# Staged construction of the seven hidden operand forms in the second half's down projection, interleaved with the last up-projection products and with the second output half of each step

A Trainium2 kernel in Tile, reviewed for correctness before it was run.

## The reference

~~~python
import math
import jax, jax.numpy as jnp
from jax import lax
import numpy as np
D_MODEL = 1024
BATCH = 1
SEQ = 2048
DEPTH = 1
N_MIXERS = 4
D_FF = 4 * D_MODEL
RMS_EPS = 1e-6
CONV_KERNEL = 31
SHORT_CONV = 3
FOX_HEADS = 16
FOX_HEAD_DIM = D_MODEL // FOX_HEADS
Q_BLOCK = 128
GLA_HEADS = 4
GLA_DK = D_MODEL // 2
GLA_DV = D_MODEL
GLA_DK_HEAD = GLA_DK // GLA_HEADS
GLA_DV_HEAD = GLA_DV // GLA_HEADS
GLA_GATE_RANK = 16
GLA_TAU = 16.0
GLA_CHUNK = 64
kernel_name = "interleaved_conv_fox_gla_hybrid"
def _layers_of(m):
    return len(range(m, DEPTH, N_MIXERS))
def rms_norm(x, g):
    x32 = x.astype(jnp.float32)
    y = x32 * lax.rsqrt(jnp.mean(x32 * x32, axis=-1, keepdims=True) + RMS_EPS)
    return (y * g.astype(jnp.float32)).astype(x.dtype)
def layer_norm(x, g, b):
    x32 = x.astype(jnp.float32)
    mu = jnp.mean(x32, axis=-1, keepdims=True)
    xc = x32 - mu
    y = xc * lax.rsqrt(jnp.mean(xc * xc, axis=-1, keepdims=True) + RMS_EPS)
    return (y * g.astype(jnp.float32) + b.astype(jnp.float32)).astype(x.dtype)
def conformer_conv(x, w_in, b_in, conv_w, conv_b, ln_g, ln_b, w_out, b_out):
    a, g = jnp.split(x @ w_in + b_in, 2, axis=-1)
    h = a * jax.nn.sigmoid(g)
    h = lax.conv_general_dilated(
        h, conv_w[:, None, :].astype(h.dtype), window_strides=(1,),
        padding=[(CONV_KERNEL - 1, 0)],
        dimension_numbers=("NWC", "WIO", "NWC"),
        feature_group_count=D_MODEL) + conv_b
    h = jax.nn.silu(layer_norm(h, ln_g, ln_b))
    return h @ w_out + b_out
def short_gated_conv(x, w_in, conv_w, w_out):
    S = x.shape[1]
    gate_b, gate_c, h = jnp.split(x @ w_in, 3, axis=-1)
    u = gate_c * h
    up = jnp.pad(u, ((0, 0), (SHORT_CONV - 1, 0), (0, 0)))
    conv = conv_w[0] * up[:, 0:S]
    for k in range(1, SHORT_CONV):
        conv = conv + conv_w[k] * up[:, k:k + S]
    return (gate_b * conv) @ w_out
def forgetting_attention(x, w_qkv, q_g, k_g, w_f, b_f, w_out):
    Bsz, S, _ = x.shape
    q, k, v = jnp.split(x @ w_qkv, 3, axis=-1)
    heads = lambda t: t.reshape(Bsz, S, FOX_HEADS, FOX_HEAD_DIM).transpose(0, 2, 1, 3)
    q = rms_norm(heads(q), q_g)
    k = rms_norm(heads(k), k_g)
    v = heads(v)
    log_f = jax.nn.log_sigmoid((x @ w_f + b_f).astype(jnp.float32))
    c = jnp.cumsum(log_f, axis=1).transpose(0, 2, 1)
    n_blk = S // Q_BLOCK
    qb = q.reshape(Bsz, FOX_HEADS, n_blk, Q_BLOCK, FOX_HEAD_DIM).transpose(2, 0, 1, 3, 4)
    cb = c.reshape(Bsz, FOX_HEADS, n_blk, Q_BLOCK).transpose(2, 0, 1, 3)
    starts = jnp.arange(n_blk, dtype=jnp.int32) * Q_BLOCK
    key_pos = jnp.arange(S, dtype=jnp.int32)
    scale = FOX_HEAD_DIM ** -0.5
    def block(args):
        q_i, c_i, start = args
        s = jnp.einsum("bhqd,bhkd->bhqk", q_i, k).astype(jnp.float32) * scale
        s = s + c_i[..., :, None] - c[:, :, None, :]
        q_pos = start + jnp.arange(Q_BLOCK, dtype=jnp.int32)
        s = jnp.where(key_pos[None, :] <= q_pos[:, None], s, -jnp.inf)
        p = jax.nn.softmax(s, axis=-1)
        return jnp.einsum("bhqk,bhkd->bhqd", p.astype(v.dtype), v)
    o = lax.map(block, (qb, cb, starts))
    o = o.transpose(1, 0, 3, 2, 4).reshape(Bsz, S, D_MODEL)
    return o @ w_out
def gated_linear_attention(x, w_in, w_g1, w_g2, b_g, o_g, w_out):
    Bsz, S, _ = x.shape
    q, k, v, r = jnp.split(x @ w_in, [GLA_DK, 2 * GLA_DK, 2 * GLA_DK + GLA_DV], axis=-1)
    log_a = jax.nn.log_sigmoid(((x @ w_g1) @ w_g2 + b_g).astype(jnp.float32)) / GLA_TAU
    nc = S // GLA_CHUNK
    def chunks(t, dh):
        return t.astype(jnp.float32).reshape(Bsz, nc, GLA_CHUNK, GLA_HEADS, dh).transpose(1, 0, 3, 2, 4)
    qc = chunks(q, GLA_DK_HEAD) * (GLA_DK_HEAD ** -0.5)
    kc = chunks(k, GLA_DK_HEAD)
    vc = chunks(v, GLA_DV_HEAD)
    b = jnp.cumsum(chunks(log_a, GLA_DK_HEAD), axis=-2)
    b_last = b[..., -1:, :]
    q_t = qc * jnp.exp(b)
    k_t = kc * jnp.exp(-b)
    k_dec = kc * jnp.exp(b_last - b)
    causal = jnp.tril(jnp.ones((GLA_CHUNK, GLA_CHUNK), dtype=bool))
    att = jnp.where(causal, jnp.einsum("nbhtd,nbhsd->nbhts", q_t, k_t), 0.0)
    o_intra = jnp.einsum("nbhts,nbhse->nbhte", att, vc)
    def step(state, inp):
        q_i, kd_i, v_i, dl_i = inp
        o_i = jnp.einsum("bhtd,bhde->bhte", q_i, state)
        state = state * jnp.exp(dl_i)[..., None] + jnp.einsum("bhsd,bhse->bhde", kd_i, v_i)
        return state, o_i
    s0 = jnp.zeros((Bsz, GLA_HEADS, GLA_DK_HEAD, GLA_DV_HEAD), jnp.float32)
    _, o_inter = lax.scan(step, s0, (q_t, k_dec, vc, b_last[..., 0, :]))
    o = rms_norm(o_intra + o_inter, o_g)
    o = o.transpose(1, 0, 3, 2, 4).reshape(Bsz, S, GLA_DV).astype(x.dtype)
    return (o * jax.nn.silu(r)) @ w_out
def squared_relu_mlp(x, w1, w2):
    return jnp.square(jax.nn.relu(x @ w1)) @ w2
def setup_inputs(seed: int = 0) -> dict:
    key = jax.random.key(seed)
    ks = iter(jax.random.split(key, 40))
    f32 = jnp.float32
    def nrm(shape, scale):
        return jax.random.normal(next(ks), shape, f32) * scale
    def gain(shape):
        return 1.0 + nrm(shape, 0.05)
    nA, nB, nC, nD = (_layers_of(m) for m in range(N_MIXERS))
    D = D_MODEL
    return {
        "x": nrm((BATCH, SEQ, D), 1.0),
        "mix_norm": gain((DEPTH, D)),
        "mlp_norm": gain((DEPTH, D)),
        "mlp_w1": nrm((DEPTH, D, D_FF), D ** -0.5),
        "mlp_w2": nrm((DEPTH, D_FF, D), D_FF ** -0.5),
        "a_w_in": nrm((nA, D, 2 * D), D ** -0.5),
        "a_b_in": nrm((nA, 2 * D), 0.02),
        "a_conv_w": nrm((nA, CONV_KERNEL, D), CONV_KERNEL ** -0.5),
        "a_conv_b": nrm((nA, D), 0.02),
        "a_ln_g": gain((nA, D)),
        "a_ln_b": nrm((nA, D), 0.02),
        "a_w_out": nrm((nA, D, D), D ** -0.5),
        "a_b_out": nrm((nA, D), 0.02),
        "b_w_in": nrm((nB, D, 3 * D), D ** -0.5),
        "b_conv_w": nrm((nB, SHORT_CONV, D), SHORT_CONV ** -0.5),
        "b_w_out": nrm((nB, D, D), D ** -0.5),
        "c_w_qkv": nrm((nC, D, 3 * D), D ** -0.5),
        "c_q_norm": gain((nC, FOX_HEAD_DIM)),
        "c_k_norm": gain((nC, FOX_HEAD_DIM)),
        "c_w_f": nrm((nC, D, FOX_HEADS), 0.1 * D ** -0.5),
        "c_b_f": 2.0 + nrm((nC, FOX_HEADS), 1.0),
        "c_w_out": nrm((nC, D, D), D ** -0.5),
        "d_w_in": nrm((nD, D, 2 * GLA_DK + 2 * GLA_DV), D ** -0.5),
        "d_w_g1": nrm((nD, D, GLA_GATE_RANK), D ** -0.5),
        "d_w_g2": nrm((nD, GLA_GATE_RANK, GLA_DK), GLA_GATE_RANK ** -0.5),
        "d_b_g": nrm((nD, GLA_DK), 0.02),
        "d_o_norm": gain((nD, GLA_DV_HEAD)),
        "d_w_out": nrm((nD, GLA_DV, D), GLA_DV ** -0.5),
    }
def reference(x, mix_norm, mlp_norm, mlp_w1, mlp_w2,
              a_w_in, a_b_in, a_conv_w, a_conv_b, a_ln_g, a_ln_b, a_w_out, a_b_out,
              b_w_in, b_conv_w, b_w_out,
              c_w_qkv, c_q_norm, c_k_norm, c_w_f, c_b_f, c_w_out,
              d_w_in, d_w_g1, d_w_g2, d_b_g, d_o_norm, d_w_out):
    for i in range(DEPTH):
        m, j = i % N_MIXERS, i // N_MIXERS
        h = rms_norm(x, mix_norm[i])
        if m == 0:
            y = conformer_conv(h, a_w_in[j], a_b_in[j], a_conv_w[j], a_conv_b[j],
                               a_ln_g[j], a_ln_b[j], a_w_out[j], a_b_out[j])
        elif m == 1:
            y = short_gated_conv(h, b_w_in[j], b_conv_w[j], b_w_out[j])
        elif m == 2:
            y = forgetting_attention(h, c_w_qkv[j], c_q_norm[j], c_k_norm[j],
                                     c_w_f[j], c_b_f[j], c_w_out[j])
        else:
            y = gated_linear_attention(h, d_w_in[j], d_w_g1[j], d_w_g2[j], d_b_g[j],
                                       d_o_norm[j], d_w_out[j])
        x = x + y
        x = x + squared_relu_mlp(rms_norm(x, mlp_norm[i]), mlp_w1[i], mlp_w2[i])
    return x
_drawn_inputs = setup_inputs
def setup_inputs(seed=0):
    import zlib
    import numpy as np
    out = dict(_drawn_inputs(seed))
    spreads = {}
    factors = {'a_b_in': 4.834, 'a_conv_b': 2.802, 'a_ln_b': 5.095, 'a_b_out': 3.09}
    for name, (base, spread) in spreads.items():
        noise = np.random.default_rng([zlib.crc32(name.encode()), seed]).standard_normal(out[name].shape)
        drawn = base * np.exp(spread * noise) if base else spread * noise
        out[name] = __import__('jax').numpy.asarray(drawn.astype(out[name].dtype))
    for name, factor in factors.items():
        out[name] = (out[name] * factor).astype(out[name].dtype)
    return out
~~~

## The kernel before

This version passed the check below.

~~~python
from contextlib import ExitStack
import numpy as np
import concourse.bass as bass
import concourse.tile as tile
from concourse import mybir
from concourse._compat import with_exitstack
from concourse.masks import make_identity
F32 = mybir.dt.float32
F32R = mybir.dt.float32r
AF = mybir.ActivationFunctionType
ALU = mybir.AluOpType
PSUM = bass.MemoryType.PSUM
P = 128
D = 1024
S = 2048
F = 4096
TAPS = 31
HALO = TAPS - 1
EPS = 1e-6
T = 512
NB = S // T
KD = D // P
NF = F // P
G = 4
NG = NF // G
WAIT, GAP, LATE = 7, 9, 2
EARLY = 12
N_LD = {"in": 4, "out": 2}
START = ((8, 6), (18, 6))
HT = HALO + T
V_MIX, V_BIN, V_CB, V_LG, V_LB, V_BO, V_MLP = 0, 8, 24, 32, 40, 48, 56
NV = 64
@with_exitstack
def conformer_mlp(ctx: ExitStack, tc, xT, w_in, w_out, w1, w2, vecs, conv_w, outT):
    nc = tc.nc
    pool = lambda name, **k: ctx.enter_context(tc.tile_pool(name=name, **k))
    const = pool("const", bufs=1)
    dram = pool("dram", bufs=1, space=bass.MemoryType.DRAM)
    psl = pool("psl", bufs=1, space=PSUM)
    front = ctx.enter_context(ExitStack())
    acts = sb = front.enter_context(tc.tile_pool(name="sb", bufs=1))
    n_act, n_tmp = 2 * KD, 4
    psp = front.enter_context(tc.tile_pool(name="psp", bufs=5, space=PSUM))
    psc = front.enter_context(tc.tile_pool(name="psc", bufs=2, space=PSUM))
    vec = const.tile([P, NV], F32, name="vec")
    nc.sync.dma_start(vec, vecs)
    cw = const.tile([P, KD, TAPS], F32, name="cw")
    nc.sync.dma_start(cw, conv_w)
    ident = const.tile([P, P], F32, name="ident")
    make_identity(nc, ident)
    nc.vector.tensor_scalar_mul(ident, ident, float(D))
    inv = const.tile([P, P], F32, name="inv")
    nc.vector.memset(inv, 1.0 / D)
    inv_r = const.tile([P, P], F32R, name="inv_r")
    nc.scalar.copy(inv_r, inv)
    mhalf = const.tile([P, NB], F32, name="mhalf")
    nc.gpsimd.memset(mhalf, -0.5)
    def v(col):
        return vec[:, col : col + 1]
    def halves(hl, src, eng):
        nc.scalar.copy(hl[:, 0, :], src)
        eng.tensor_sub(hl[:, 1, :], src, hl[:, 0, :].bitcast(F32))
    def act_tile():
        return acts.tile([P, 2, T], F32R, name="act", tag="act", bufs=n_act)
    def hid_tile():
        return sb.tile([P, 2, T], F32R, name="hid", tag="hid", bufs=2 * G)
    def act_split(src, eng=nc.vector):
        hl = act_tile()
        halves(hl, src, eng)
        return hl
    def hid_split(src, eng=nc.vector):
        hl = hid_tile()
        halves(hl, src, eng)
        return hl
    def raw_w():
        return sb.tile([P, KD * P], F32, name="raw", tag="raw", bufs=2)
    def w_tile():
        return sb.tile([P, 2, KD * P], F32R, name="w", tag="w", bufs=3)
    def load_w2(g, m, eng=nc.vector):
        raw, hl = raw_w(), w_tile()
        nc.sync.dma_start(raw.rearrange("p (s c) -> p s c", s=4), w2[g // 2, m // 4][:, :, g % 2, m // 2 % 2, :])
        halves(hl, raw, eng)
        def w(x, k, a):
            at = (2 * x + k % 2) * 2 * P + k // 2 * P
            return hl[:, a, at : at + P]
        return w
    def load_w(src, eng=nc.vector):
        raw, hl = raw_w(), w_tile()
        nc.sync.dma_start(raw, src)
        halves(hl, raw, eng)
        return lambda k, a: hl[:, a, k * P : (k + 1) * P]
    tasks = []
    def poll():
        for t in list(tasks):
            t[1] -= 1
            while t[1] <= 0:
                n = next(t[0], None)
                if n is None:
                    tasks.remove(t)
                    break
                t[1] = n
    def spawn(gen):
        tasks.append([gen, 1])
        return tasks[-1]
    def finish(t):
        for _ in t[0]:
            pass
        if t in tasks:
            tasks.remove(t)
    def mm(ps, w, xs):
        for k, x in enumerate(xs):
            for i, (a, b) in enumerate(((0, 0), (0, 1), (1, 0))):
                nc.tensor.matmul(
                    ps,
                    lhsT=w(k, a),
                    rhs=x[:, b, :],
                    start=k == 0 and i == 0,
                    stop=k == len(xs) - 1 and i == 2,
                )
            poll()
    def bank():
        return psp.tile([P, T], F32, name="ps", tag="ps")
    def halo_tile():
        return sb.tile([P, HT], F32, name="h", tag="h", bufs=2 * KD)
    def tmp(name, ln=False):
        return sb.tile([P, T], F32, name=name, tag="lt" if ln else "t", bufs=3 if ln else n_tmp)
    def stream(name, src, n=T, tag="st"):
        t = sb.tile([P, HT], F32, name=name, tag=tag, bufs=3)
        nc.sync.dma_start(t[:, :n], src)
        return t[:, :n]
    def x_tile(k, b):
        return stream("xt", xT[k * P : (k + 1) * P, b * T : (b + 1) * T])
    def stat_buf(ln, name, dtype):
        tag, bufs = ("lstat", 3) if ln else ("stat", 4)
        return sb.tile([P, T], dtype, name=name, tag=tag, bufs=bufs)
    class Stats:
        def __init__(self, ln, eng=nc.gpsimd):
            self.ln, self.eng, self.acc = ln, eng, None
        def bank(self):
            return psl.tile([P, T], F32, name="lps", tag="lps")
        def buf(self, name, dtype=F32):
            return stat_buf(self.ln, name, dtype)
        def add(self, k, t, eng=None):
            eng = eng or self.eng
            if k == 0:
                self.acc = t
            elif k == 1:
                out = self.buf("acc")
                eng.tensor_add(out, self.acc, t)
                self.acc = out
            else:
                eng.tensor_add(self.acc, self.acc, t)
        def add_square(self, k, t, eng=None):
            q = tmp("sq", self.ln)
            nc.scalar.activation(q, t, AF.Square)
            self.add(k, q, eng)
        def mean(self):
            with tc.high_priority():
                pm = self.bank()
                nc.tensor.matmul(pm, lhsT=inv, rhs=self.acc, start=True, stop=True)
                out = self.buf("mean")
                nc.scalar.copy(out, pm)
            return out
        def token_rstd(self):
            pv = self.bank()
            for t in range(T // P):
                nc.tensor.matmul(
                    pv[:, t : t + 1],
                    lhsT=self.acc[:, t * P : (t + 1) * P],
                    rhs=inv[:, 0:1],
                    start=True,
                    stop=True,
                )
            with tc.high_priority():
                var = sb.tile([P, T // P], F32, name="var", tag="var", bufs=2)
                nc.vector.tensor_scalar_add(var, pv[:, : T // P], EPS)
                r = sb.tile([P, T // P], F32, name="r", tag="r", bufs=2)
                nc.gpsimd.tensor_tensor(r, var, mhalf, op=ALU.pow)
                rr = sb.tile([P, 2, T // P], F32R, name="rr", tag="rr", bufs=2)
                nc.vector.tensor_copy(rr[:, 0, :], r)
                nc.vector.tensor_sub(rr[:, 1, :], r, rr[:, 0, :].bitcast(F32))
                dg = []
                for i in range(2):
                    dg.append(self.buf("dg", F32R))
                    for t in range(T // P):
                        half = rr[:, i, t : t + 1].bitcast(F32)
                        nc.vector.tensor_scalar_mul(dg[i][:, t * P : (t + 1) * P], ident, half)
            return dg
        def spread(self, dg):
            pr = self.bank()
            for i in range(2):
                nc.tensor.matmul(pr, lhsT=inv_r, rhs=dg[i], start=i == 0, stop=i == 1)
            with tc.high_priority():
                out = self.buf("rstd")
                nc.scalar.copy(out, pr)
            return out
        def rstd(self):
            with tc.high_priority():
                return self.spread(self.token_rstd())
        def rstd_later(self, wait, gap):
            yield wait
            dg = self.token_rstd()
            yield gap
            return self.spread(dg)
    def x_kept(k, b):
        t = halo_tile()[:, :T]
        nc.sync.dma_start(t, xT[k * P : (k + 1) * P, b * T : (b + 1) * T])
        return t
    def scaled(k, x):
        hl = act_tile()
        nc.scalar.mul(hl[:, 0, :], x, v(V_MIX + k))
        nc.vector.scalar_tensor_tensor(
            hl[:, 1, :], x, v(V_MIX + k), hl[:, 0, :].bitcast(F32), ALU.mult, ALU.subtract
        )
        return hl
    def normed(k, x, rs, sp):
        xn = tmp("xn")
        nc.vector.scalar_tensor_tensor(xn, x, v(V_MIX + k), rs, ALU.mult, ALU.mult)
        return sp(xn)
    tails = [const.tile([P, HALO], F32, name=f"tail{j}") for j in range(KD)]
    spill = [[dram.tile([P, HALO + T], F32, name=f"spill{j}_{i}") for i in range(2)] for j in range(KD)]
    conv_out = [[dram.tile([P, T], F32, name=f"conv{j}_{i}") for i in range(2)] for j in range(KD)]
    def glu_weights(j, eng=nc.gpsimd):
        return [load_w(w_in[c], eng) for c in (j, KD + j)]
    def glu_weights_early(j, eng):
        out = []
        for c in (j, KD + j):
            raw = raw_w()
            nc.sync.dma_start(raw, w_in[c])
            hl = [hid_split(raw[:, h * T : (h + 1) * T], eng) for h in range(2)]
            out.append(lambda k, a, hl=hl: hl[k // 4][:, a, k % 4 * P : (k % 4 + 1) * P])
        return out
    def glu_mm(w, xs):
        pa, pg = bank(), bank()
        mm(pa, w[0], xs)
        mm(pg, w[1], xs)
        return pa, pg
    def glu(j, b, pa, pg, rs=None):
        sg = tmp("sg")
        if rs is None:
            nc.scalar.activation(sg, pg, AF.Sigmoid, bias=v(V_BIN + KD + j))
        else:
            nc.vector.tensor_mul(sg, pg, rs)
            nc.scalar.activation(sg, sg, AF.Sigmoid, bias=v(V_BIN + KD + j))
            ar = tmp("ar")
            nc.vector.tensor_mul(ar, pa, rs)
            pa = ar
        keep = b < 2
        h = halo_tile() if keep else sb.tile([P, HT], F32, name="hs", tag="st", bufs=3)
        nc.vector.scalar_tensor_tensor(h[:, HALO : HALO + T], pa, v(V_BIN + j), sg, ALU.add, ALU.mult)
        if b == 0:
            nc.gpsimd.memset(h[:, :HALO], 0.0)
        else:
            nc.scalar.copy(h[:, :HALO], tails[j])
        if b < NB - 1:
            nc.scalar.copy(tails[j], h[:, T : T + HALO])
        if not keep:
            nc.sync.dma_start(spill[j][b - 2], h[:, : HALO + T])
        return h
    def conv(j, h):
        acc = psc.tile([P, T], F32, name="cacc", tag="cacc")
        nc.vector.tensor_scalar(acc, h[:, 0:T], cw[:, j, 0:1], v(V_CB + j), ALU.mult, ALU.add)
        for k in range(1, TAPS):
            out = acc if k < TAPS - 1 else h[:, HALO : HALO + T]
            nc.vector.scalar_tensor_tensor(out, h[:, k : k + T], cw[:, j, k : k + 1], acc, ALU.mult, ALU.add)
        return h[:, HALO : HALO + T]
    def normalised(j, xc, rs):
        y = tmp("y", True)
        nc.vector.tensor_mul(y, xc, rs)
        s = tmp("s", True)
        nc.scalar.activation(s, y, AF.Silu, scale=v(V_LG + j), bias=v(V_LB + j))
        return s
    def conv_kept(hs):
        st = Stats(True)
        for j in range(KD):
            st.add(j, conv(j, hs[j]))
        return st
    def ln_kept(hs, st):
        mu = st.mean()
        for j in range(KD):
            xc = hs[j][:, HALO : HALO + T]
            nc.vector.tensor_sub(xc, xc, mu)
            st.add_square(j, xc, nc.vector)
        rs = st.rstd()
        return [act_split(normalised(j, hs[j][:, HALO : HALO + T], rs)) for j in range(KD)]
    def ln_spilled(i):
        st = Stats(True)
        for j in range(KD):
            c = conv(j, stream("hc", spill[j][i], HT, "hc"))
            st.add(j, c)
            nc.sync.dma_start(conv_out[j][i], c)
        mu = st.mean()
        for j in range(KD):
            c = stream("c", conv_out[j][i], tag="hc")
            nc.vector.tensor_sub(c, c, mu)
            st.add_square(j, c, nc.vector)
            nc.sync.dma_start(conv_out[j][i], c)
        rs = st.rstd()
        for j in range(KD):
            s = normalised(j, stream("xc", conv_out[j][i], tag="hc"), rs)
            nc.sync.dma_start(conv_out[j][i], s)
    def project(b, ss, eng=nc.vector):
        x2, xs = [], []
        st = Stats(False)
        for m in range(KD):
            w = load_w(w_out[m], eng)
            ps = bank()
            mm(ps, w, ss)
            o = halo_tile()[:, :T]
            nc.vector.scalar_tensor_tensor(o, ps, v(V_BO + m), x_tile(m, b), ALU.add, ALU.add)
            x2.append(o)
            st.add_square(m, o)
        def norm():
            rs = yield from st.rstd_later(WAIT, GAP)
            for m in range(KD):
                xn = tmp("xn2")
                nc.vector.scalar_tensor_tensor(xn, x2[m], v(V_MLP + m), rs, ALU.mult, ALU.mult)
                xs.append(act_split(xn))
                yield 1
        return x2, xs, spawn(norm())
    def mlp_up(g, xs, eng=nc.vector):
        hid = [[] for _ in xs]
        for j in range(G):
            w = load_w(w1[g * G + j], eng)
            for i, x in enumerate(xs):
                ps = bank()
                mm(ps, w, x)
                r = tmp("relu")
                nc.scalar.activation(r, ps, AF.Relu)
                s = tmp("s2")
                nc.scalar.activation(s, r, AF.Square)
                hid[i].append(hid_split(s))
        return hid
    def mlp_down(g, blocks, hid, x2, eng=nc.vector):
        for m in range(KD):
            if m % 2 == 0:
                w = load_w2(g, m, eng)
            for i, b in enumerate(blocks):
                ps = bank()
                mm(ps, lambda k, a: w(m % 2, k, a), hid[i])
                nc.vector.tensor_add(x2[i][m], x2[i][m], ps)
                if g == NG - 1:
                    nc.gpsimd.dma_start(outT[m * P : (m + 1) * P, b * T : (b + 1) * T], x2[i][m])
    def mlp(g, blocks, x2, xs, eng=nc.vector):
        mlp_down(g, blocks, mlp_up(g, xs, eng), x2, eng)
    xs, hs = {b: [] for b in range(NB)}, {0: [], 1: []}
    raws, first = [raw_w(), raw_w()], [w_tile(), w_tile()]
    x0 = []
    for k in range(KD):
        x0.append(x_kept(k, 0))
        if k % 4 == 0:
            for i in range(2):
                part = slice(k * P, (k + 4) * P)
                nc.sync.dma_start(raws[i][:, part], w_in[i * KD][:, part])
                halves(first[i][:, :, part], raws[i][:, part], nc.vector)
        xs[0].append(scaled(k, x0[k]))
    ws = [[lambda k, a, hl=hl: hl[:, a, k * P : (k + 1) * P] for hl in first]]
    def start(b, x, out):
        st = Stats(False, nc.vector)
        for k in range(KD):
            st.add_square(k, x[k])
        rs = yield from st.rstd_later(*START[b])
        out.append(rs)
        if b:
            for k in range(KD):
                xs[b].append(normed(k, x[k], rs, act_split))
                yield 1
    rs0 = []
    t0 = spawn(start(0, x0, rs0))
    poll()
    ws.append(glu_weights_early(1, nc.vector))
    x1 = [x_kept(k, 1) for k in range(KD)]
    pss = [glu_mm(ws[0], xs[0])]
    t1 = spawn(start(1, x1, []))
    ws.append(glu_weights_early(2, nc.gpsimd))
    pss.append(glu_mm(ws[1], xs[0]))
    finish(t0)
    hs[0] += [glu(j, 0, *pss[j], rs0[0]) for j in range(2)]
    hs[0].append(glu(2, 0, *glu_mm(ws[2], xs[0]), rs0[0]))
    finish(t1)
    hs[1] += [glu(j, 1, *glu_mm(ws[j], xs[1])) for j in range(3)]
    def late(b, sp):
        st = Stats(False)
        for k in range(KD):
            st.add_square(k, x_tile(k, b))
            yield LATE
        rs = yield from st.rstd_later(WAIT, GAP)
        for k in range(KD):
            xs[b].append(normed(k, x_tile(k, b), rs, lambda t: sp(t, nc.gpsimd)))
            yield LATE
    t2 = spawn(late(2, hid_split))
    for j in range(3, KD):
        w = glu_weights(j)
        hs[0].append(glu(j, 0, *glu_mm(w, xs[0]), rs0[0]))
        if j == 6:
            finish(t2)
            t3 = spawn(late(3, act_split))
        hs[1].append(glu(j, 1, *glu_mm(w, xs[1])))
    finish(t3)
    def glu_late(j):
        w = glu_weights(j)
        for b in (2, 3):
            glu(j, b, *glu_mm(w, xs[b]))
    for j in range(KD - 1):
        glu_late(j)
    ss = ln_kept(hs[0], conv_kept(hs[0]))
    a2, a, t = project(0, ss, nc.gpsimd)
    glu_late(KD - 1)
    finish(t)
    for g in range(4):
        mlp(g, [0], [a2], [a], nc.gpsimd)
    hid = mlp_up(4, [a], nc.gpsimd)
    ss = ln_kept(hs[1], conv_kept(hs[1]))
    b2, b, t = project(1, ss, nc.gpsimd)
    mlp_down(4, [0], hid, [a2], nc.gpsimd)
    finish(t)
    for g in range(5):
        mlp(g, [1], [b2], [b], nc.gpsimd if g == 0 else nc.vector)
    for g in range(5, NG):
        mlp(g, [0, 1], [a2, b2], [a, b])
    for i in range(2):
        ln_spilled(i)
    front.close()
    def reopened(name, stack, **k):
        return stack.enter_context(tc.tile_pool(name=name, bufs=1, reuse_waits="tile", **k))
    psp = reopened("psb", ctx, space=PSUM)
    low, wts, high, mid, top, sb = [reopened(n, ctx) for n in ("low", "wts", "high", "mid", "top", "sb2")]
    taken = [0]
    def act_pair(name="act"):
        n = taken[0] % 14
        taken[0] += 1
        side, pool_, bufs = ("high", high, 6) if n < 6 else ("low", low, 8)
        return pool_.tile([P, 2, 2, T], F32R, name=name, tag=side, bufs=bufs)
    class Split:
        def __init__(self):
            self.pairs = []
        def add(self, src):
            k = len(self.parts())
            if k % 2 == 0:
                self.pairs.append([act_pair(), 0])
            self.pairs[-1][1] += 1
            halves(self.parts()[k], src, nc.vector)
        def add_pair(self, src):
            t = act_pair()
            self.pairs.append([t, 2])
            nc.scalar.copy(t[:, 0], src)
            nc.vector.tensor_sub(t[:, 1], src, t[:, 0].bitcast(F32))
        def parts(self):
            return [t[:, :, i, :] for t, n in self.pairs for i in range(n)]
    def mid_tile(name):
        return mid.tile([P, T], F32, name=name, tag="m", bufs=3)
    def tmp(name, ln=False):
        return mid_tile(name)
    def pair(name):
        return sb.tile([P, 2, T], F32, name=name, tag="pair", bufs=4)
    def stat_buf(ln, name, dtype):
        return sb.tile([P, 2, T], dtype, name=name, tag="pair", bufs=4)[:, 0, :]
    def pair_tile(name):
        return pair(name)[:, 0, :]
    def xbank():
        return psp.tile([P, T], F32, name="px", tag="ps", bufs=3)
    def ybank():
        return psp.tile([P, T], F32, name="py", tag="py", bufs=2)
    def zbank():
        return psp.tile([P, T], F32, name="pz", tag="pz", bufs=2)
    def w_split(src, eng=nc.vector):
        n = src.shape[-1]
        tag, bufs = ("wq", 2) if n == 2 * T else ("wh", 4)
        hl = wts.tile([P, 2, n], F32R, name="w", tag=tag, bufs=bufs)
        nc.scalar.copy(hl[:, 0, :n], src)
        eng.tensor_sub(hl[:, 1, :n], src, hl[:, 0, :n].bitcast(F32))
        return hl
    def raw_wq(src):
        t = top.tile([P, 2 * T], F32, name="rawq", tag="rawq", bufs=4)
        nc.sync.dma_start(t if src.shape == t.shape else t.rearrange("p (k q c) -> p k q c", k=2, q=2), src)
        return t
    def sum_tile(name):
        return mid.tile([P, 2 * T], F32, name=name, tag="s", bufs=2)
    def wide(name, tag="out"):
        return wts.tile([P, 2, T], F32, name=name, tag=tag, bufs=N_LD[tag])
    def loaded(src, name="ld"):
        t = wide(name, "in")
        if len(src.shape) == 2:
            t = t[:, 0, :]
        nc.sync.dma_start(t, src)
        return t
    def product(ps, hl, xs, offs, first=True):
        n = len(xs)
        for k, (off, x) in enumerate(zip(offs, xs)):
            for i, (a, b) in enumerate(((0, 0), (0, 1), (1, 0))):
                nc.tensor.matmul(
                    ps,
                    lhsT=hl[:, a, off : off + P],
                    rhs=x[:, b, :],
                    start=first and k == 0 and i == 0,
                    stop=k == n - 1 and i == 2,
                    skip_group_check=True,
                )
            poll()
    x2_pairs = [[dram.tile([P, 2, T], F32, name=f"x2_{b}_{m}") for m in range(KD // 2)] for b in range(2)]
    def x2d(b, m):
        return x2_pairs[b][m // 4 * 2 + m % 2][:, m // 2 % 2, :]
    def load_plain(src):
        raw = raw_wq(src)
        hl = w_split(raw)
        return lambda k, a: hl[:, a, k * P : (k + 1) * P]
    def project_spilled(b, ss, norm, w0=None):
        st = Stats(False)
        for m in range(KD):
            w = w0 if w0 and m == 0 else load_plain(w_out[m])
            ps = xbank()
            mm(ps, w, ss)
            xt = loaded(xT[m * P : (m + 1) * P, (b + 2) * T : (b + 3) * T], "xt")
            o = wide("x2")[:, 0, :]
            nc.vector.scalar_tensor_tensor(o, ps, v(V_BO + m), xt, ALU.add, ALU.add)
            nc.sync.dma_start(x2d(b, m), o)
            st.add_square(m, o)
        return spawn(norm(st))
    def x_normed(b, m, rs, xn):
        x = loaded(x2d(b, m), "x2")
        nc.vector.scalar_tensor_tensor(xn, x, v(V_MLP + m), rs, ALU.mult, ALU.mult)
        return xn
    HK = KD // 2
    form = {n: Split() for n in ("B11", "B21", "B22", "T1", "T2", "T3", "T4")}
    n0 = [None] * HK
    def norm_first(st):
        rs = yield from st.rstd_later(WAIT, GAP)
        for k in range(HK):
            if k == 0:
                first = act_pair("n0").bitcast(F32)
                n0[:2] = first[:, 0], first[:, 1]
            elif k > 1:
                n0[k] = sum_tile("n0").rearrange("p (y c) -> p y c", y=2)
            for y in range(2):
                form["B11" if y == 0 else "B21"].add(x_normed(0, y * HK + k, rs, n0[k][:, y, :]))
                yield 1
    def norm_second(st):
        rs = yield from st.rstd_later(WAIT, GAP)
        for k in range(HK):
            b11, b21 = n0[k][:, 0, :], n0[k][:, 1, :]
            b12 = x_normed(1, k, rs, mid_tile("n1"))
            t1, t2 = mid_tile("t1"), mid_tile("t2")
            nc.vector.tensor_sub(t1, b12, b11)
            b22 = x_normed(1, HK + k, rs, b11)
            nc.vector.tensor_sub(t2, b22, t1)
            form["T2"].add(t2)
            form["T1"].add(t1)
            yield 4
            nc.vector.tensor_sub(b12, b22, b12)
            form["T3"].add(b12)
            nc.vector.tensor_sub(b21, b21, t2)
            yield 4
        for k in range(HK):
            form["B22"].add(n0[k][:, 0, :])
            form["T4"].add(n0[k][:, 1, :])
            yield 4
    def second_input(i):
        ss = Split()
        for j in range(KD):
            ss.add(loaded(conv_out[j][i], "s"))
        return ss.parts()
    with tc.high_priority():
        w0 = load_plain(w_out[0])
        ss = second_input(0)
    ta = project_spilled(0, ss, norm_first, w0)
    tb = project_spilled(1, second_input(1), norm_second)
    finish(ta)
    NQ = NF // 2
    HIDDEN = ("B11", "B21", "B22", "B12")
    hid_d = [dram.tile([P, 4, 4, T], F32, name=f"hid_{g}") for g in range(NQ // 4)]
    IN_ORDER = [k * P for k in range(HK)]
    def added(ps, t, out):
        nc.vector.tensor_add(out, ps, t)
        return out
    def squared_relu(c, src=None):
        nc.scalar.activation(c, c if src is None else src, AF.Relu)
        nc.scalar.activation(c, c, AF.Square)
        return c
    class Quad:
        def __init__(self, q):
            self.q, self.early = q, False
        def keep(self, n, t):
            i = HIDDEN.index(n)
            nc.gpsimd.dma_start(hid_d[self.q // 4][:, self.q % 4, i : i + t.shape[1], :], t)
        def product(self, ps, half, n, first=True):
            w, off = half
            product(ps, w, form[n].parts(), [off + k for k in IN_ORDER], first)
        def high(self):
            self.a1 = raw_wq(w1[2 * self.q])
            self.x = xbank()
        def split_high(self):
            w = w_split(self.a1)
            self.w11, self.w12 = (w, 0), (w, T)
        def sums(self):
            a2 = raw_wq(w1[2 * self.q + 1])
            a11, a12, a21, a22 = self.a1[:, :T], self.a1[:, T:], a2[:, :T], a2[:, T:]
            self.s = sum_tile("s")
            s2, s1 = self.s[:, :T], self.s[:, T:]
            nc.vector.tensor_add(s1, a21, a22)
            nc.vector.tensor_sub(s2, s1, a11)
            nc.vector.tensor_sub(a21, a11, a21)
            self.s4, self.a2, self.s2 = a12, a2, s2
        def split_sums(self):
            w = w_split(self.s)
            self.ws2, self.ws1 = (w, 0), (w, T)
        def split_low(self):
            self.ws3 = w_split(self.a2[:, :T]), 0
        def split_last(self):
            nc.vector.tensor_sub(self.s4, self.s4, self.s2)
            self.ws4 = w_split(self.s4), 0
            self.w22 = w_split(self.a2[:, T:]), 0
        def p1(self):
            self.product(self.x, self.w11, "B11")
            self.c1 = pair_tile("p1")
            nc.scalar.copy(self.c1, self.x)
        def p2(self):
            y = ybank()
            self.product(y, self.w12, "B21")
            self.ca = wide("ca", "in")
            squared_relu(added(y, self.c1, self.ca[:, 0, :]))
        def leave(self):
            self.early = dram.tile([P, T], F32, name=f"p1_{self.q}")
            nc.gpsimd.dma_start(self.early, self.c1)
            self.keep("B11", self.ca[:, :1, :])
        def resume(self):
            self.high()
            self.ca = wide("ca", "in")
            self.c1 = self.ca[:, 1, :]
            nc.sync.dma_start(self.c1, self.early)
        def copied(self, ps, name):
            t = pair_tile(name)
            if self.early:
                return added(ps, self.c1, t)
            nc.scalar.copy(t, ps)
            return t
        def p6(self):
            self.product(self.x, self.ws2, "T2", first=bool(self.early))
            self.u2 = self.copied(self.x, "u2")
        def p5(self):
            self.z = zbank()
            self.product(self.z, self.ws1, "T1")
            self.c5 = self.copied(self.z, "p5")
        def p7(self):
            self.product(self.x, self.ws3, "T3", first=False)
            self.cb = wide("cb")
            squared_relu(added(self.x, self.c5, self.cb[:, 0, :]))
        def p3(self):
            self.product(self.z, self.ws4, "B22", first=False)
            squared_relu(added(self.z, self.u2, self.cb[:, 1, :]))
            self.keep("B22", self.cb)
        def p4(self):
            self.product(self.x, self.w22, "T4", first=False)
            c21 = self.ca[:, 1, :]
            if self.early:
                squared_relu(added(self.x, self.c1, c21))
            else:
                squared_relu(c21, self.x)
            if self.early:
                self.keep("B21", self.ca[:, 1:, :])
            else:
                self.keep("B11", self.ca)
    quads = [Quad(q) for q in range(NQ)]
    for u in quads[:EARLY]:
        u.high()
        u.split_high()
        u.p1()
        u.p2()
        u.leave()
    finish(tb)
    last = None
    for u in quads:
        if u.early:
            u.resume()
            u.sums()
        else:
            u.high()
            u.split_high()
            u.sums()
            u.p1()
        if last:
            last.p3()
        u.split_sums()
        if not u.early:
            u.p2()
        u.split_low()
        u.p6()
        u.split_last()
        if last:
            last.p4()
        u.p5()
        u.p7()
        last = u
    last.p3()
    last.p4()
    def hidden(g):
        out = {n: Split() for n in form}
        raws = []
        for k in range(0, 4, 2):
            raw = {}
            for n in HIDDEN:
                if n in ("B11", "B12"):
                    raw[n] = wide("ld", "in")
                else:
                    raw[n] = wts.tile([P, 2, T], F32, name="ld", tag="wh", bufs=4)
                nc.sync.dma_start(raw[n], hid_d[g][:, k : k + 2, HIDDEN.index(n), :])
            raws.append(raw)
        for r in raws:
            out["B11"].add_pair(r["B11"])
        for r in raws:
            out["B21"].add_pair(r["B21"])
            nc.vector.tensor_sub(r["B11"], r["B12"], r["B11"])
        for r in raws:
            nc.vector.tensor_sub(r["B12"], r["B22"], r["B12"])
            t2 = wide("t2")
            nc.vector.tensor_sub(t2, r["B22"], r["B11"])
            out["T2"].add_pair(t2)
            nc.vector.tensor_sub(r["B21"], r["B21"], t2)
        for n, t in (("T1", "B11"), ("T3", "B12"), ("B22", "B22"), ("T4", "B21")):
            for r in raws:
                out[n].add_pair(r[t])
        return {n: t.parts() for n, t in out.items()}
    def blocks(g, o):
        a11, a12, a21, a22 = [raw_wq(w2[g, o][:, i]) for i in range(4)]
        s1, s2 = sum_tile("s1"), sum_tile("s2")
        yield w_split(a11)
        yield w_split(a12)
        nc.vector.tensor_add(s1, a21, a22)
        nc.vector.tensor_sub(s2, s1, a11)
        yield w_split(s2)
        nc.vector.tensor_sub(a21, a11, a21)
        yield w_split(s1)
        nc.vector.tensor_sub(a12, a12, s2)
        yield w_split(a21)
        yield w_split(a12)
        yield w_split(a22)
    def both(tiles, hs, w, first=True):
        for i, ps in enumerate(tiles):
            product(ps, w, hs, [k // 2 * T + i * 2 * P + k % 2 * P for k in range(4)], first)
    steps = NG // 2
    h = hidden(0)
    for g in range(steps):
        end = g == steps - 1
        for o in range(2):
            def base(x, n):
                t = wide("x2")
                nc.sync.dma_start(t, x2_pairs[n][2 * o + x])
                return t
            def kept(ts, name, x, n):
                t = pair(name)
                x2 = base(x, n) if end else None
                for i, ps in enumerate(ts):
                    if end:
                        nc.vector.tensor_add(t[:, i, :], ps, x2[:, i, :])
                    else:
                        nc.scalar.copy(t[:, i, :], ps)
                return t
            def out(x, n, t, ts=()):
                for i, ps in enumerate(ts):
                    nc.vector.tensor_add(t[:, i, :], ps, t[:, i, :])
                if not end:
                    nc.gpsimd.dma_start(x2_pairs[n][2 * o + x], t, accum_op=ALU.add)
                    return
                for i in range(2):
                    m = 4 * o + 2 * i + x
                    nc.sync.dma_start(outT[m * P : (m + 1) * P, (n + 2) * T : (n + 3) * T], t[:, i, :])
            ws = blocks(g, o)
            px, py, pz = [[f() for _ in range(2)] for f in (xbank, ybank, zbank)]
            w = [next(ws) for _ in range(3)]
            both(px, h["B11"], w[0])
            p1 = kept(px, "p1", 0, 0)
            w.append(next(ws))
            both(py, h["B21"], w[1])
            out(0, 0, p1, py)
            w.append(next(ws))
            both(px, h["T2"], w[2], first=False)
            u2 = kept(px, "u2", 0, 1)
            w.append(next(ws))
            both(pz, h["T1"], w[3])
            p5 = kept(pz, "p5", 1, 1)
            w.append(next(ws))
            both(px, h["T3"], w[4], first=False)
            out(1, 1, p5, px)
            both(pz, h["B22"], w[5], first=False)
            out(0, 1, u2, pz)
            both(px, h["T4"], w[6], first=False)
            out(1, 0, kept(px, "c", 1, 0))
            if o == 0 and not end:
                nxt = hidden(g + 1)
        h = nxt
def _tiles(w, group, side=1):
    k, m = w.shape
    t = w.reshape(k // (group * P), group, P, m // (side * P), side, P).transpose(0, 3, 2, 4, 1, 5)
    return np.ascontiguousarray(t.reshape(k // (group * P), m // (side * P), P, side * group * P))
def _cols(a):
    return a.reshape(-1, P).T
def kernel(**inputs):
    import concourse.bacc as bacc
    from concourse.bass_utils import run_bass_kernel_spmd
    a = {k: np.asarray(v) for k, v in inputs.items()}
    arrays = {
        "xT": np.ascontiguousarray(a["x"][0].T),
        "w_in": _tiles(a["a_w_in"][0], KD)[0],
        "w_out": _tiles(a["a_w_out"][0], KD)[0],
        "w1": _tiles(a["mlp_w1"][0], KD)[0],
        "w2": np.ascontiguousarray(
            a["mlp_w2"][0].reshape(NG // 2, 2, 2, 2, P, 2, 2, 2, P).transpose(0, 5, 4, 7, 3, 1, 6, 2, 8)
        ).reshape(NG // 2, 2, P, 4, 2, 2, 2 * P),
        "vecs": np.ascontiguousarray(
            np.concatenate(
                [
                    _cols(a[n][0])
                    for n in ("mix_norm", "a_b_in", "a_conv_b", "a_ln_g", "a_ln_b", "a_b_out", "mlp_norm")
                ],
                axis=1,
            )
        ),
        "conv_w": np.ascontiguousarray(a["a_conv_w"][0].reshape(TAPS, KD, P).transpose(2, 1, 0)),
    }
    nc = bacc.Bacc("TRN2", target_bir_lowering=False, num_devices=1, dynamic_dma_scratch_size=4096)
    args = [
        nc.dram_tensor(f"in_{n}", x.shape, mybir.dt.from_np(x.dtype), kind="ExternalInput").ap()
        for n, x in arrays.items()
    ]
    args.append(nc.dram_tensor("outT", (D, S), F32, kind="ExternalOutput").ap())
    with tile.TileContext(nc) as tc:
        conformer_mlp(tc, *args)
    r = run_bass_kernel_spmd(nc, [{f"in_{n}": x for n, x in arrays.items()}], core_ids=[0])
    return np.ascontiguousarray(r.results[0]["outT"].T)[None]
~~~

## The change

The down projection over the two spilled blocks multiplies seven Winograd-style operand forms of the hidden activations, and those forms were built in one burst per step. The change makes `hidden` a generator with eight stages. Each `next` lets the loads, one form's split and its subtractions be issued right after the product that last reads the corresponding old form. The first step's forms are started before the last quad's `p3` and `p4`. The T2 difference moves from the "out" tag to the "pair" tag so that it can live across several stages.

~~~diff
--- before.py
+++ after.py
@@ -658,17 +658,56 @@
             if self.early:
                 self.keep("B21", self.ca[:, 1:, :])
             else:
                 self.keep("B11", self.ca)
+    def hidden(g, out):
+        raws = []
+        for k in range(0, 4, 2):
+            raw = {}
+            for n in HIDDEN:
+                if n in ("B11", "B12"):
+                    raw[n] = wide("ld", "in")
+                else:
+                    raw[n] = wts.tile([P, 2, T], F32, name="ld", tag="wh", bufs=4)
+                nc.sync.dma_start(raw[n], hid_d[g][:, k : k + 2, HIDDEN.index(n), :])
+            raws.append(raw)
+        out.update({n: Split() for n in form})
+        def split(n, t):
+            for r in raws:
+                out[n].add_pair(r[t])
+        def sub(t, a, b):
+            for r in raws:
+                if t not in r:
+                    r[t] = pair("t2")
+                nc.vector.tensor_sub(r[t], r[a], r[b])
+        yield
+        split("B11", "B11")
+        sub("B11", "B12", "B11")
+        yield
+        split("B21", "B21")
+        sub("T2", "B22", "B11")
+        yield
+        split("T2", "T2")
+        yield
+        split("T1", "B11")
+        sub("B12", "B22", "B12")
+        yield
+        split("T3", "B12")
+        sub("B21", "B21", "T2")
+        yield
+        split("B22", "B22")
+        yield
+        split("T4", "B21")
+        yield
     quads = [Quad(q) for q in range(NQ)]
     for u in quads[:EARLY]:
         u.high()
         u.split_high()
         u.p1()
         u.p2()
         u.leave()
     finish(tb)
-    last = None
+    last, h = None, {}
     for u in quads:
         if u.early:
             u.resume()
             u.sums()
@@ -689,37 +728,15 @@
             last.p4()
         u.p5()
         u.p7()
         last = u
+    coming = hidden(0, h)
+    for _ in range(6):
+        next(coming)
     last.p3()
+    next(coming)
     last.p4()
-    def hidden(g):
-        out = {n: Split() for n in form}
-        raws = []
-        for k in range(0, 4, 2):
-            raw = {}
-            for n in HIDDEN:
-                if n in ("B11", "B12"):
-                    raw[n] = wide("ld", "in")
-                else:
-                    raw[n] = wts.tile([P, 2, T], F32, name="ld", tag="wh", bufs=4)
-                nc.sync.dma_start(raw[n], hid_d[g][:, k : k + 2, HIDDEN.index(n), :])
-            raws.append(raw)
-        for r in raws:
-            out["B11"].add_pair(r["B11"])
-        for r in raws:
-            out["B21"].add_pair(r["B21"])
-            nc.vector.tensor_sub(r["B11"], r["B12"], r["B11"])
-        for r in raws:
-            nc.vector.tensor_sub(r["B12"], r["B22"], r["B12"])
-            t2 = wide("t2")
-            nc.vector.tensor_sub(t2, r["B22"], r["B11"])
-            out["T2"].add_pair(t2)
-            nc.vector.tensor_sub(r["B21"], r["B21"], t2)
-        for n, t in (("T1", "B11"), ("T3", "B12"), ("B22", "B22"), ("T4", "B21")):
-            for r in raws:
-                out[n].add_pair(r[t])
-        return {n: t.parts() for n, t in out.items()}
+    next(coming)
     def blocks(g, o):
         a11, a12, a21, a22 = [raw_wq(w2[g, o][:, i]) for i in range(4)]
         s1, s2 = sum_tile("s1"), sum_tile("s2")
         yield w_split(a11)
@@ -734,14 +751,17 @@
         yield w_split(a12)
         yield w_split(a22)
     def both(tiles, hs, w, first=True):
         for i, ps in enumerate(tiles):
-            product(ps, w, hs, [k // 2 * T + i * 2 * P + k % 2 * P for k in range(4)], first)
+            product(ps, w, hs.parts(), [k // 2 * T + i * 2 * P + k % 2 * P for k in range(4)], first)
     steps = NG // 2
-    h = hidden(0)
     for g in range(steps):
         end = g == steps - 1
+        coming, later = iter(()), {}
         for o in range(2):
+            if o == 1 and not end:
+                coming = hidden(g + 1, later)
+                next(coming)
             def base(x, n):
                 t = wide("x2")
                 nc.sync.dma_start(t, x2_pairs[n][2 * o + x])
                 return t
@@ -768,26 +788,31 @@
             w = [next(ws) for _ in range(3)]
             both(px, h["B11"], w[0])
             p1 = kept(px, "p1", 0, 0)
             w.append(next(ws))
+            next(coming, None)
             both(py, h["B21"], w[1])
             out(0, 0, p1, py)
             w.append(next(ws))
+            next(coming, None)
             both(px, h["T2"], w[2], first=False)
             u2 = kept(px, "u2", 0, 1)
             w.append(next(ws))
+            next(coming, None)
             both(pz, h["T1"], w[3])
             p5 = kept(pz, "p5", 1, 1)
             w.append(next(ws))
+            next(coming, None)
             both(px, h["T3"], w[4], first=False)
             out(1, 1, p5, px)
+            next(coming, None)
             both(pz, h["B22"], w[5], first=False)
             out(0, 1, u2, pz)
+            next(coming, None)
             both(px, h["T4"], w[6], first=False)
             out(1, 0, kept(px, "c", 1, 0))
-            if o == 0 and not end:
-                nxt = hidden(g + 1)
-        h = nxt
+            next(coming, None)
+        h = later
 def _tiles(w, group, side=1):
     k, m = w.shape
     t = w.reshape(k // (group * P), group, P, m // (side * P), side, P).transpose(0, 3, 2, 4, 1, 5)
     return np.ascontiguousarray(t.reshape(k // (group * P), m // (side * P), P, side * group * P))
~~~

## The check

The check is the build for the chip, then a run in the instruction-level simulator with its race detector on. The run must end, and the outputs must be finite and agree with the reference within bounds. The ways it can end:

A. it passes
B. a data race: two accesses to the same memory (SBUF, PSUM or DRAM) that nothing orders, a PSUM bank conflict among them
C. a semaphore race: a wait that different increments can meet, or an increment or clear that is not ordered with a wait and can change what the wait sees
D. deadlock or hang: instructions wait on each other for ever, whether the build finds the cycle, the simulator stops, or the run times out
E. NaN or inf turns up in an output or on the way
F. wrong values: finite, but they differ from the reference by more than the check allows
G. a read of memory that was never written or still holds another tile's data, or an access out of bounds
H. the build refuses the kernel: no space, an operand or instruction that the hardware rules do not allow, or a check of the builder such as low-precision accumulation
I. the chip stops the program with an error

## The review, before the run

**Generator counts.** `hidden` has eight yields: loads, B11, B21, T2, T1, T3, B22, T4. The first use takes 6 + 1 + 1 = 8. In the loop, `next(coming)` plus seven `next(coming, None)` also make 8, so no form is short when `h = later` runs. For `o == 0` and for the last step, `iter(())` returns None. `later` stays empty only in the last step, where nothing reads it afterwards.

**Algebra over in-place buffers.** Raw B11 is split, then becomes B12 − B11 (T1). T2 = B22 − T1. B12 becomes B22 − B12 (T3) after T1 has used the old B12. B21 is split before `sub("B21", "B21", "T2")` makes T4. B22 is never overwritten. These are the same values as before. Each overwrite follows the split or subtraction that reads the old value in the trace, so Tile orders the WAR.

**Operand slots (high 6 + low 8 = 14).** A full set of forms takes 14 pairs, so each set returns to the same ring positions. In the loop the stages run B11, B21, T2, T1, T3, B22, T4. Each comes right after the `both(...)` that makes the last use of that old form at `o == 1`.

For the first set, `taken` is 23, so B11 starts at index 9. Everything through T3 can take slots freed by `p1`, `p2`, `p6`, `p5` and `p7`. The second B22 pair may need the slot of the old T4, which only `last.p4()` frees. That product needs nothing from the new set, so it can go first.

**"in" slots (4).** Four raw tiles are wanted while `last.ca` still lives, so the last B12 load waits for `p4` and its `keep`. `p4` allocates no tile: it uses `self.x`, `w22`, old T4 and `ca`. There is no cycle. The loop has no other user of "in".

**"wh" slots (4).** Two of the four raw loads wait for `ws4` and `w22`, freed by `p3` and `p4`. `p3` also allocates nothing: `z`, `u2` and `cb` exist already. `blocks` splits only 2T-wide sources and so uses "wq".

Waiting for a slot freed later in the code is already normal here: `w = [next(ws) for _ in range(3)]` asks for three tiles of a two-slot tag.

**"pair" slots (4), the least trusted place.** At `o == 1` first writes run p1, t2, t2, u2, p5, c.
- The T2 tiles, `u2` and `p5` fill all four slots once p1 has gone. `p5` needs p1's slot, freed by `out(0, 0, p1, py)` and its DMA, which depend on B21 and not on `p5`.
- `c` can take a T2 slot, freed by `sub("B21", "B21", "T2")`. That needs the B21 and T2 splits, whose slots come from products already issued.
- `u2` must follow the T2 writes in tag order. Those need only the loads and the B11 split, whose slots the first product of `o == 1` frees.
- At the first hand-over only `last.u2` is live beside the two T2 tiles, three of four. Neither `p3` nor `p4` asks for a pair tile. No cycle appears.

**DRAM.** `hid_d[0]` is written by quads 0 to 3, while the last quad writes `hid_d[3]`, a separate tile. Later reads of `hid_d[g + 1]` follow all writes in the trace. The accumulating DMAs to `x2_pairs` are unchanged.

**PSUM.** 3 + 2 + 2 banks plus `lps` make eight, as before. `hidden` touches none, and the start flags and product order are unchanged.

**Shapes and engines.** `pair("t2")` is [P, 2, T] F32, as the old `wide("t2")` was, and `add_pair` accepts it. The subtractions have both SBUF inputs at partition 0, so the cross-quadrant hazard in the Trainium skill's "VectorE: DVE Perf Modes" does not arise. No tag grows, so the SBUF layout keeps its size.

**Python.** `both` now calls `hs.parts()`, matching the `Split` objects in `h`. The parameter `out` only shadows the later function inside the generator.

Chances: A 92%, B 1%, C 0.5%, D 4%, E 0.3%, F 1%, G 0.5%, H 0.5%, I 0.2%.
Forecast: A.

## The result

The version passed the check. It also gave the right result on a Trainium2 chip.

## An earlier try

An earlier version of this change deadlocked:

~~~text
DeadlockException: Deadlock detected!
Tile rawq_12521 (needed by I-12522, InstDMACopy from kernel.py::475) is waiting for a slot of tag 'rawq' (without tag= or offset=, a tile's tag is its name) of pool 'top' (bufs=4); all of that tag's slots are held by rawq_12296, rawq_12302, rawq_12517, rawq_12519.
Tile w_12366 (needed by I-12367, InstTensorCopy from kernel.py::470) is waiting for a slot of tag 'wh' of pool 'wts' (bufs=4); all of that tag's slots are held by ld_12282, ld_12284, ld_12290, ld_12292.
Tile act_12487 (needed by I-12488, InstTensorCopy from kernel.py::446) is waiting for a slot of tag 'low' of pool 'low' (bufs=8); all of that tag's slots are held by act_10455, act_10502, act_10505, act_12341, act_12344, act_12369, act_12372, act_12400.
Tile act_12460 (needed by I-12461, InstTensorCopy from kernel.py::446) is waiting for a slot of tag 'high' of pool 'high' (bufs=6); all of that tag's slots are held by act_10243, act_10364, act_10452, act_12403, act_12436, act_12439.
Tile ld_12748 (needed by I-12749, InstDMACopy from kernel.py::671) is waiting for a slot of tag 'in' of pool 'wts' (bufs=4); all of that tag's slots are held by ca_12362, ld_12286, ld_12294, ld_12742.
[cut]
~~~

From that version to this one:

~~~diff
--- before.py
+++ after.py
@@ -677,7 +677,7 @@
         def sub(t, a, b):
             for r in raws:
                 if t not in r:
-                    r[t] = wide("t2")
+                    r[t] = pair("t2")
                 nc.vector.tensor_sub(r[t], r[a], r[b])
         yield
         split("B11", "B11")
@@ -708,10 +708,6 @@
     finish(tb)
     last, h = None, {}
     for u in quads:
-        end = u is quads[-1]
-        if end:
-            coming = hidden(0, h)
-            next(coming)
         if u.early:
             u.resume()
             u.sums()
@@ -723,26 +719,19 @@
         if last:
             last.p3()
         u.split_sums()
-        if end:
-            next(coming)
         if not u.early:
             u.p2()
         u.split_low()
-        if end:
-            next(coming)
         u.p6()
         u.split_last()
-        if end:
-            next(coming)
         if last:
             last.p4()
         u.p5()
-        if end:
-            next(coming)
         u.p7()
-        if end:
-            next(coming)
         last = u
+    coming = hidden(0, h)
+    for _ in range(6):
+        next(coming)
     last.p3()
     next(coming)
     last.p4()
~~~

## Why

The riskiest place is slot order at the hand-over from the quads to the first `hidden(0, h)`. The earlier try deadlocked there.

**The earlier cycle.** The earlier try made the first `next(coming)` at the top of the last quad's trip. In code order the raw loads came first, then `u.p2()`, then `u.split_low()`, then `u.p7()`. `ld_12282`, `ld_12284`, `ld_12290` and `ld_12292` fit the issue order of the two raw B21 and two raw B22 tiles, and they hold all four "wh" slots. `w_12366` comes after `ca_12362`, the tile of `p2`. The next "wh" tile in the code is the one of `split_low`, so it is `ws3`. It is later in the code than its holders and waits for one of them.

Those raw tiles are read last by `split("B22", "B22")` and `split("T4", "B21")`, both later still. New B22 needs a "high" pair, which queues behind the new T3 pair, `act_12460`. By the counting below, that pair needs slots of the old T3. The old T3 is last read by `p7`, whose product needs `ws3`. The loop is closed.

**Why it is open now.** The generator starts after the quad loop, so `split_low` and `p7` precede the loads. Of the old "wh" tiles only `ws4` and `w22` still have readers later in the code. The later loads wait for `last.p3()` and `last.p4()`. Neither asks for a slot: `z`, `x`, `u2`, `cb` and `ca` all exist. In "in", the last raw B12 waits for `ca`, freed by the `keep` in `p4`. These loads may wait for that later work, because it asks for no slot.

**Operand pairs.** `taken` is 23 at the start, so the old set holds:

- B11 and B21: two low each
- T2: one low, one high
- T1 and T3: two high each
- B22: one high, one low
- T4: two low

The new set, from index 9, needs the same tags form by form. The stages follow the product order: B11, B21, T2, T1, T3, B22, T4. Every later step adds 14 and starts at index 9 again. Each form therefore takes what its predecessor freed.

**Pair slots.** At `o == 1`, `p1`, two T2 tiles and `u2` fill four slots. `p5` can take the slot that `out(0, 0, p1, py)` frees. `c` follows `sub("B21", "B21", "T2")`.

**Values.** Raw B11 and raw B21 are split before they are overwritten, for example `split("B21", "B21")` three stages before T4 goes into the same tile; raw B12 is not itself a form and is overwritten only after the T1 subtraction has read it. Swapping those would give wrong sums (not run). Eight stages meet eight `next` calls. One `next` fewer would leave T4 empty, so its product would issue no matmul and the result would be finite but wrong (not run).

**Not settled.** The later start and the move of `t2` from "out" to "pair" came together. The printed lines, which are cut, name no "out" waiter, and the cycle above does not use that tag. The late start with `t2` in "out" was not run. Nor do these runs say how much overlap was gained.

## On a chip

A simulator pass alone leaves real engine and DMA timing open, and the skill page "PSUM — Partial Sum Buffer" says the chip does not arbitrate a bank collision but raises an error. Here the stated result closes that question for the runs made: the version also gave the right result on a Trainium2 chip.

## The review in hindsight

The forecast was right. The deciding step was to ask, for each load that must wait, whether the work that frees its slot asks for a slot itself: "`p4` allocates no tile" and "`p3` also allocates nothing". That is the property the earlier try lacked, since there `split_low` still had to get a "wh" slot after the raw loads had taken all four.

Three small points remain. The review gave least trust to the "pair" slots, while the earlier try broke through "wh" together with the operand pairs.

It also said "The second B22 pair may need the slot of the old T4, which only `last.p4()` frees." Counting the old set shows otherwise. Old B22 sits at indices 5 and 7, one high and one low, and new B22 at 5 and 6, again one high and one low. `last.p3()` frees exactly what is needed.

Finally, "Waiting for a slot freed later in the code is already normal here" proves nothing by itself. The earlier try also waited for a slot freed later in the code and hung; here the wait is harmless because `p3` and `p4` ask for no slot.

## What to carry to other kernels

When loads or splits are moved earlier to overlap with running work, list for every tag the tiles that the remaining old work still has to get. If the moved tiles fill the tag and are released only through that old work, the build deadlocks, as "wh" did here. A wait for a slot freed later in the code deadlocks when the freeing work, or any work that it waits for in turn, needs the waiting tile or a slot that queues behind it, so follow that whole chain. With a ring of operand buffers, count per form and per pool that the new set needs what the old one frees, in the same order.
